# A change to a kernel

A Trainium2 kernel in Tile. Each change is traced through the code before it is run; then its result is given, and at the end why.

## The inputs

From the reference program:

~~~python
D_MODEL = 1024
BATCH = 1
SEQ = 256
DEPTH = 2
HEAD_DIM = 64
NSA_HEADS = 8
NSA_KV_GROUPS = 2
NSA_HPG = NSA_HEADS // NSA_KV_GROUPS
MOBA_HEADS = 8
CMP_STRIDE = 16
CMP_LEN = 2 * CMP_STRIDE
CMP_HIDDEN = 128
SEL_BLOCK = 64
SEL_TOPK = 16
WINDOW = 512
MOBA_BLOCK = 256
MOBA_TOPK = 3
Q_CHUNK = 128
ROPE_THETA = 10000.0
D_FF = -(-8 * D_MODEL // (3 * 256)) * 256
NEG = -1e30
FORCE_SCORE = 1e4
NSA_QW = NSA_HEADS * HEAD_DIM
NSA_KVW = NSA_KV_GROUPS * HEAD_DIM
NSA_GATEW = NSA_HEADS * 3
MOBA_W = MOBA_HEADS * HEAD_DIM
BRANCH_GATEW = 2 * D_MODEL
IN_SPLITS = (NSA_QW, NSA_KVW, NSA_KVW, NSA_KVW, NSA_KVW, NSA_KVW, NSA_KVW, NSA_GATEW, MOBA_W, MOBA_W, MOBA_W, BRANCH_GATEW)
IN_COLS = NSA_QW + 6 * NSA_KVW + NSA_GATEW + 3 * MOBA_W + BRANCH_GATEW
CHUNK = 64
Q_BLOCK = 128
MEM_LEN = 256
NORM_EPS = 1e-6
D_FF_2 = 2816
DIFF_HEADS = 4
DIFF_HEAD_DIM = 64
DIFF_V_DIM = 2 * DIFF_HEAD_DIM
SB_HEADS = 8
SB_HEAD_DIM = 64
A_QK_WIDTH = 2 * DIFF_HEADS * DIFF_HEAD_DIM
def setup_inputs(seed=0):
    out = dict(first_inputs(seed))
    for name, value in second_inputs(seed + 1).items():
        if name != "x":
            out[name + "_2"] = value
    return out
def setup_inputs(seed=0):
    import zlib
    import numpy as np
    out = dict(_drawn_inputs(seed))
    spreads = {}
    factors = {'norm_mix': 8.0,
     'norm_ffn': 5.013,
     'nsa_q_gain': 8.0,
     'nsa_k_gain': 8.0,
     'nsa_cmp_pe': 3.975,
     'moba_q_gain': 8.0,
     'moba_k_gain': 8.0,
     'ffn_norm_2': 3.946,
     'mix_norm_2': 3.044,
     'diff_q_norm_2': 7.067,
     'diff_k_norm_2': 7.668,
     'diff_subln_2': 7.844,
     'mla_q_norm_2': 8.0,
     'mla_kv_norm_2': 8.0,
     'mla_qk_norm_q_2': 8.0,
     'mla_qk_norm_k_2': 8.0,
     'xm_norm_2': 8.0,
     'xm_mem_norm_2': 8.0,
     'xm_q_norm_2': 8.0,
     'xm_k_norm_2': 8.0}
    for name, (base, spread) in spreads.items():
        noise = np.random.default_rng([zlib.crc32(name.encode()), seed]).standard_normal(out[name].shape)
        drawn = base * np.exp(spread * noise) if base else spread * noise
        out[name] = __import__('jax').numpy.asarray(drawn.astype(out[name].dtype))
    for name, factor in factors.items():
        out[name] = (out[name] * factor).astype(out[name].dtype)
    return out
~~~

## The kernel

This version passes the check below. Parts that the changes do not touch are left out, as marked.

~~~python
from collections import deque
from contextlib import ExitStack, nullcontext
import numpy as np
import concourse.bass as bass
import concourse.tile as tile
from concourse import mybir
from concourse.masks import make_identity
F32 = mybir.dt.float32
F32R = mybir.dt.float32r
BF16 = mybir.dt.bfloat16
I32 = mybir.dt.int32
AF = mybir.ActivationFunctionType
ALU = mybir.AluOpType
AX = mybir.AxisListType
PSUM = bass.MemoryType.PSUM
D = 1024
FF = 2816
P = 128
NEG = -1e30
EPS = 1e-6
IN_COLS = 4888
def body(tc, a, out, stop_at=None):
    nc = tc.nc
    V, S, T, G = nc.vector, nc.scalar, nc.tensor, nc.gpsimd
# ... lines 25 to 27 left out
    cp = pool("const", 1)
# ... lines 29 to 33 left out
    pp = pool("pp", 2)
    smp = pool("sm", 4)
    psp = pool("ps", 4, space=PSUM)
    def a4(name, dt=F32):
        return a4p.tile([P, 4, 256], dt, tag="a4", name=name)
    def t4(name, dt=F32):
        return t4p.tile([P, 1024], dt, tag="t4", name=name)
    def t2(name, dt=F32):
        return t2p.tile([P, 512], dt, tag="t2", name=name)
    TAGS = {"sc": "sc", "z": "sc", "yo": "yo", "later": "pt", "cmph": "yo", "cmpo": "yo", "cmpv": "yo"}
    BUFS = {"sc": 2, "pt": 2, "yo": 1, "pj": 3}
    def ps(name, tag=None):
        tag = tag or TAGS.get(name) or ("pt" if name.startswith("pt") else "pj")
        return psp.tile([P, 512], F32, tag=tag, name=name, bufs=BUFS[tag])
    def sm(n, name, dt=F32, bufs=None):
        return smp.tile([P, n], dt, tag=f"{name}{n}", name=name, bufs=bufs or (3 if n < 8 else 2 if n < 32 else 1))
    def bc(ap, axis, shape):
        return ap.unsqueeze(axis).to_broadcast(shape)
    side = deque()
    def run_side(n=1):
        for _ in range(n):
            if side:
                side.popleft()()
    gate = {"left": 0, "act": None, "dve": None}
    def gated_issue(ins):
        return tc.issue_after(ins) if gate["left"] > 0 and ins is not None else nullcontext()
    class W:
        def __init__(self, src, k, n, early=False):
            raw = rawp.tile([P, 2048], F32, tag="raw", name="raw")
            r = raw[:, : k * n].rearrange("p (k n) -> p k n", k=k)
            nc.sync.dma_start(r, src.rearrange("(k p) n -> p k n", p=P))
            self.half, self.parts = k // 2, []
            m = self.half * n
            if not early:
                wh = hlp.tile([P, 2048], F32R, tag="wh", name="wh")
                wl = hlp.tile([P, 2048], F32R, tag="wl", name="wl")
            for i in range(2):
                ks = slice(i * self.half, (i + 1) * self.half)
                if early:
                    pair = [a4("we", F32R).rearrange("p k n -> p (k n)")[:, 0:m] for _ in range(2)]
                else:
                    pair = [y[:, i * m : (i + 1) * m] for y in (wh, wl)]
                hi, lo = [y.rearrange("p (k n) -> p k n", n=n) for y in pair]
                with gated_issue(gate["act"]):
                    S.copy(hi, r[:, ks])
                with gated_issue(gate["dve"]):
                    V.tensor_sub(lo, r[:, ks], hi)
                self.parts.append((hi, lo))
            if not early:
                run_side()
                gate["left"] -= 1
        def h(self, k, sl=slice(None)):
            return self.parts[k // self.half][0][:, k % self.half, sl]
        def l(self, k, sl=slice(None)):
            return self.parts[k // self.half][1][:, k % self.half, sl]
    def drain(gen):
        for _ in gen:
            pass
    def weave(main, fill, ratio):
        due = 0.0
        for w in main:
            due += w * ratio
            while fill is not None and due > 0:
                got = next(fill, None)
                if got is None:
                    fill = None
                else:
                    due -= got
        if fill is not None:
            drain(fill)
    def chain(*gens):
        for g in gens:
            yield from g
# ... lines 107 to 110 left out
        T.matmul(o, lh, rh, start=first, stop=False)
        T.matmul(o, lh, rl, start=False, stop=False)
        T.matmul(o, ll, rh, start=False, stop=last)
    ident = cp.tile([P, P], F32, name="ident")
    make_identity(nc, ident)
    identb = cp.tile([P, P], BF16, name="identb")
    make_identity(nc, identb)
    causal = cp.tile([P, P], BF16, name="causal")
    G.memset(causal, 0.0)
    G.affine_select(out=causal, in_=causal, compare_op=ALU.is_ge, fill=NEG, base=0, pattern=[[-1, P]], channel_multiplier=1)
    chunkm = cp.tile([P, P], BF16, name="chunkm")
    G.memset(chunkm, 0.0)
    G.memset(chunkm[0:64, 64:128], NEG)
# ... lines 124 to 132 stand in the diff
    ntri = cp.tile([P, P], F32, name="ntri")
    G.memset(ntri, -1.0)
    G.affine_select(out=ntri, in_=ntri, compare_op=ALU.is_gt, fill=0.0, base=0, pattern=[[-1, P]], channel_multiplier=1)
    nones = cp.tile([P, P], F32, name="nones")
    G.memset(nones, -1.0)
    ones_f = t2("ones_f")[:, 0:P]
    G.memset(ones_f, 1.0)
    ones = cp.tile([P, P], F32R, name="ones")
# ... lines 141 to 146 stand in the diff
    def rstd1(s0, s1, rows=P):
        m, q, y = sm(1, "rm")[:rows], sm(1, "rq")[:rows], sm(1, "ry")[:rows]
        if s1 is None:
            V.tensor_scalar(m, s0, EPS, None, ALU.add)
        else:
            V.tensor_scalar(m, s0, s1, EPS, ALU.add, ALU.add)
        V.tensor_scalar(y.bitcast(I32), m.bitcast(I32), -0.5, GUESS - 2.0**23 * 13.0 / 27.0 - 2.0**31, ALU.mult, ALU.add)
        f = -ALPHA
        for _ in range(3):
# ... lines 156 to 164 left out
        for _ in range(3):
# ... lines 166 to 208 left out
    def rope_tables(name, g, off, nt, half, rows=P, tag=None, scale=None):
# ... lines 210 to 221 left out
    def head_rstd(srcs, H, d, inv):
        n = len(srcs) * H
        ss = sm(n, "hss")
# ... lines 225 to 229 left out
    def rope_apply(dst, xn, tab, t, H, half, rows=P):
        w = 2 * half
        b = t2("ropeb")[:rows, : H * w].rearrange("p (h s j) -> p h s j", h=H, s=2)
        x4 = xn.rearrange("p h (s j) -> p h s j", s=2)
        d4 = dst.rearrange("p h (s j) -> p h s j", s=2)
        V.tensor_tensor(b[:, :, 0], x4[:, :, 1], bc(tab[:, 1, t, 0], 1, [rows, H, half]), ALU.mult)
        V.tensor_tensor(b[:, :, 1], x4[:, :, 0], bc(tab[:, 1, t, 1], 1, [rows, H, half]), ALU.mult)
        c = tab[:, 0, t].rearrange("p s j -> p (s j)")
        V.tensor_tensor(dst, xn, bc(c, 1, [rows, H, w]), ALU.mult)
        V.tensor_tensor(dst, dst, b.rearrange("p h s j -> p h (s j)"), ALU.add)
# ... lines 240 to 247 stand in the diff
                self.lo = [a4("hTl", F32R) for _ in range(2)]
            xs, g, sh = self.xs, self.g, self.sh
# ... lines 250 to 263 stand in the diff
                p4 = pt.rearrange("p (k q) -> p k q", k=4)
# ... lines 265 to 270 stand in the diff
            return self.hi[k // 4][:, k % 4]
        def hl(self, k):
            return self.lo[k // 4][:, k % 4]
    def gain_tile(src):
        g = t4p.tile([P, 1024], F32, tag="modG", name="gainG", bufs=1)
        bload(g, src)
        return g
# ... lines 278 to 304 left out
    def down(hh, hl, K, src, evac, nxt, tags=("sc", "sc", "yo", "pj")):
        o = [[ps("dn", tags[2 * t + n]) for n in range(2)] for t in range(2)]
        nch = K // 2
        ws = []
        def go(c, w, t, n):
            ts = slice(t * P, (t + 1) * P)
            ns = slice(n * 512, (n + 1) * 512)
            for k in range(2):
                kk = 2 * c + k
                mm3(o[t][n], hh(kk)[:, ts], hl(kk)[:, ts], w.h(k, ns), w.l(k, ns), kk == 0, kk == K - 1)
        for c in range(nch):
            w = W(src[c * 2 * P : (c + 1) * 2 * P], 2, 1024)
            if c < nch - 2:
                for t in range(2):
                    for n in range(2):
# ... lines 320 to 333 stand in the diff
            T.transpose(pt[:, i * P : (i + 1) * P], src[:, i * P : (i + 1) * P], ident)
        p4 = pt[:, : n * P].rearrange("p (k q) -> p k q", k=n)
        S.activation(dst[:, :, t * P : (t + 1) * P], p4, AF.Copy) if scale is None else S.activation(
            dst[:, :, t * P : (t + 1) * P], p4, AF.Copy, scale=scale
        )
    def ffn(hh, hl, gsrc, usrc, dsrc, evac, pre, nxt):
        hid = []
        for j in range(11):
            cs_ = slice(j * 256, (j + 1) * 256)
            wg, wu = pre if j == 0 else (W(gsrc[:, cs_], 8, 256), W(usrc[:, cs_], 8, 256))
# ... lines 344 to 372 left out
    HALVES = ((0, 128), (128, 384))
    def scores(q, k, mask):
        o = ps("sc")
        T.matmul(o[:, 0:128], q[:, 0:128], k[:, 0:128], start=True, stop=False)
        T.matmul(o[:, 0:128], identb, mask, start=False, stop=True)
        T.matmul(o[:, 128:384], q[:, 128:256], k, start=True, stop=False)
        T.matmul(o[:, 256:384], identb, mask, start=False, stop=True)
        return o
    last_exp = [None]
# ... lines 382 to 388 stand in the diff
        V.reciprocal(r, su)
        if mul is not None:
            mul(r)
        return pr, r
    def scale_rows(pr, r, spans):
        for i, (lo, hi) in enumerate(spans):
            V.tensor_scalar(pr[:, lo:hi], pr[:, lo:hi], r[:, i : i + 1], None, ALU.mult)
    def evac(dst, src):
        S.copy(dst, src)
    def prob_T(p3):
        pt = ps("ptp")
        for b in range(3):
            T.transpose(pt[:, b * P : (b + 1) * P], p3[:, b * P : (b + 1) * P], ident)
        dst = pp.tile([P, 384], F32, tag="prT", name="prT", bufs=3)
        evac(dst, pt[:, 0:384])
        return dst
    def pv(o, v0, v1, pT, first=True, last=True):
        T.matmul(o, v0, pT[:, 0:256], start=first, stop=False)
        T.matmul(o[:, 128:256], v1, pT[:, 256:384], start=False, stop=last)
# ... lines 408 to 416 left out
    def attn64(nheads, q, k, v, mask, dst_h, dst_l):
        yo = [None]
        def s_stage(h, _):
            pr, r = softmax(scores(q(h), k(h), mask), HALVES)
            scale_rows(pr, r, HALVES)
            return pr
        def t_stage(h, pr):
            return prob_T(pr)
        def v_stage(h, pT):
            i, p = h % 2, h // 2
            if h % 4 == 0:
                yo[0] = ps("yo")
            pv(yo[0][64 * i : 64 * i + 64, (p % 2) * 256 : (p % 2) * 256 + 256], v(0, h), v(1, h), pT)
            if h % 4 == 3:
                split(dst_h(p - 1), dst_l(p - 1), yo[0].rearrange("p (k q) -> p k q", k=2))
# ... lines 432 to 442 stand in the diff
        yield 1760
    def xk_tile():
        return t4p.tile([P, 4, 256], F32, tag="acc", name="xk", bufs=1)
    def xv_tile():
        return t4p.tile([P, 2, 512], F32, tag="modS", name="xv", bufs=1)
    def mem_k(l, kT):
        hh, hl = memT[l]
        kg = sm(1, "xkg")
        nc.sync.dma_start(kg, a["xm_k_norm_2"][l].rearrange("(p o) -> p o", o=1), allow_slow_non_contiguous=True)
        o = []
        yield from projB(hh, hl, 8, a["xm_w_kv_2"][l][:, 0:512], 512, o)
        raw = copied(o)
        o3 = [x.rearrange("p (h d) -> p h d", h=4) for x in raw]
        r = head_rstd(o3, 4, 128, 1.0 / 128)
        yield LAT
        for t in range(2):
            xn = t2("xn")
            mul_heads(xn.rearrange("p (h d) -> p h d", h=4), o3[t], r[:, 4 * t : 4 * t + 4], 4, 128)
            transposed(kT, xn, 4, t, kg)
            yield 440
# ... lines 463 to 482 left out
    def ada_jobs(l, vecs):
        for v in vecs:
            state = {}
            def part(j, v=v, state=state, l=l):
                if j == 0:
                    state["acc"] = t4p.tile([P, 1024], F32, tag="acc", name="acc", bufs=1)
                    G.memset(state["acc"], 0.0)
                    nc.sync.dma_start(state["acc"][0:1], a["b_ada"][l : l + 1, v * D : (v + 1) * D])
                acc = state["acc"]
                r = t4p.tile([P, 1024], F32, tag="ar", name="ar", bufs=1)
                nc.sync.dma_start(r, ada_row(l, v, j))
                with gated_issue(gate["dve"]):
                    V.scalar_tensor_tensor(acc, r, cs[:, j : j + 1], acc, ALU.mult, ALU.add)
# ... lines 496 to 510 left out
        while (l, v) not in mod:
# ... lines 512 to 517 left out
    def ada_sum(l, v, ah, al, tag=None):
        dst, nb = mod_tile(l, v)
# ... lines 520 to 549 left out
    kT = t4p.tile([P, 4, 256], F32, tag="modg", name="xk0", bufs=1)
    vv = t4p.tile([P, 2, 512], F32, tag="t4", name="xv0")
# ... lines 552 to 558 left out
    def gated(l, v):
        def f(t, n, o):
            ns = slice(n * 512, (n + 1) * 512)
            tmp = t2("gx")
            V.tensor_tensor(tmp, o, gate_of(l, v)[:, ns], ALU.mult)
            V.tensor_tensor(x[t][:, ns], x[t][:, ns], tmp, ALU.add)
        return f
    def mix1(l):
        flush_side(l, 0)
# ... lines 568 to 574 stand in the diff
            angles()
        gv = smp.tile([P, 4, 64], F32, tag="gv", name="gv", bufs=1)
        for i, nm in enumerate(("nsa_q_gain", "nsa_k_gain", "moba_q_gain", "moba_k_gain")):
            bload(gv[:, i], a[nm][l])
        tq, tk, bq, bk = [
            rope_tables(f"r{i}", gv[:, i], 0, 2, 32, tag=f"ropet{i}", scale=(0.125 if i % 2 == 0 else None)) for i in range(4)
        ]
        tkc = rope_tables("rc", gv[:, 1], 64, 1, 32, rows=30, tag="ropetc")
        def queries(src, tab, n, res, pre=()):
# ... lines 584 to 586 left out
            o3 = [y.rearrange("p (h d) -> p h d", h=8) for y in raw]
            r = head_rstd(o3, 8, 64, 1.0 / 64)
            dst = a4(n)
            yield LAT
            for t in range(2):
                xn, q = t2("xn"), t2("qr")
# ... lines 593 to 605 left out
        qkv = {}
        cmp = {}
        drain(queries(win[:, 0:512], tq, "qa", qkv, pre))
        o1 = []
        drain(projB(hh, hl, 8, win[:, 512:1024], 512, o1))
        kvc = [t2p.tile([P, 4, 2, 64], F32, tag="t2", name="kvc") for _ in range(2)]
        vsw = pp.tile([P, 2, 256], F32, tag="vsw", name="vsw", bufs=1)
        ksr = [t2p.tile([P, 256], F32, tag="t2", name="ksr") for _ in range(2)]
# ... lines 614 to 618 left out
        drain(projB(hh, hl, 8, win[:, 1024:1304], 280, o2))
# ... lines 620 to 626 left out
        g4 = gates.rearrange("p (t h b) -> p t h b", t=2, h=8)
# ... lines 628 to 631 left out
        for t in range(2):
            xn = t2("xn")[:, 0:256].rearrange("p (h d) -> p h d", h=4)
# ... lines 634 to 642 left out
        def compress():
# ... lines 644 to 649 left out
            hid = []
            for i, nm in enumerate(("nsa_cmp_k_w1", "nsa_cmp_v_w1")):
# ... lines 652 to 655 left out
                blk = t2p.tile([P, 16, 2, 15], F32, tag="t2", name="blk")
                for g in range(2):
                    for s in range(2):
                        rows = slice(64 * s, 64 * s + 64)
                        base = pt[rows, g * 256 : (g + 1) * 256].rearrange("p (n c s) -> p s c n", s=2, c=8)[:, s]
# ... lines 661 to 677 left out
                S.activation(w, w, AF.Tanh, scale=float(np.float32(np.sqrt(2 / np.pi))))
                V.tensor_scalar(w, w, 0.5, 0.5, ALU.mult, ALU.add)
                V.tensor_tensor(w, w, u, ALU.mult)
                hid.append(w)
                yield 4500
            w2 = smp.tile([P, 2, 64], F32, tag="k128", name="w2", bufs=2)
            nc.sync.dma_start(w2[:, 0], a["nsa_cmp_k_w2"][l])
            nc.sync.dma_start(w2[:, 1], a["nsa_cmp_v_w2"][l])
            o = ps("cmpo")
# ... lines 687 to 697 stand in the diff
            rc = rstd1(kss, None, rows=30)
            V.tensor_scalar(kc, kc, rc, None, ALU.mult)
            kcr = smp.tile([30, 64], F32, tag="k64", name="kcr", bufs=3)
            rope_apply(kcr.unsqueeze(1), kc.unsqueeze(1), tkc, 0, 1, 32, rows=30)
            kcd = smp.tile([30, 2, 64], F32, tag="k128", name="kcd", bufs=2)
            S.copy(kcd, bc(kcr, 1, [30, 2, 64]))
            pt = ps("ptkc")
# ... lines 705 to 711 stand in the diff
            chain(
                queries(win[:, 1304:1816], bq, "qb", qkv),
                values(win[:, 2328:2840], "vb", qkv),
                queries(win[:, 1816:2328], bk, "kb", qkv),
            ),
            FC,
# ... lines 718 to 724 stand in the diff
            def s_stage(u, _):
                h, b = u // 2, u % 2
# ... lines 727 to 764 stand in the diff
        th = [a4("th") for _ in range(4)]
        def branch_gates(js):
            for j in js:
                w = W(win[:, 2840 + j * 256 : 2840 + (j + 1) * 256], 8, 256)
                o = ps("gbr")
                for jj in range(2):
                    f = slice(jj * P, (jj + 1) * P)
# ... lines 772 to 796 left out
        for c in range(2):
            ws = [W(a[n][l][:, c * 512 : (c + 1) * 512], 4, 512) for n in ("w_up_nsa", "w_up_moba")]
            for jj in range(2):
# ... lines 800 to 809 left out
                V.scalar_tensor_tensor(m1, th[c][:, f2], 1.0, o[0], ALU.add, ALU.mult)
                V.scalar_tensor_tensor(m2, th[2 + c][:, f2], 1.0, o[1], ALU.add, ALU.mult)
                V.tensor_tensor(m1, m1, m2, ALU.add)
                S.activation(mh[c][:, f2], m1, AF.Copy, scale=0.5)
                V.scalar_tensor_tensor(ml[c][:, f2], m1, 0.5, mh[c][:, f2], ALU.mult, ALU.subtract)
        flush_side(l, 2)
        down((lambda k: mh[k // 4][:, k % 4]), (lambda k: ml[k // 4][:, k % 4]), 8, a["w_out"][l], gated(l, 2), nxt)
    def ffn1(l):
        flush_side(l, 3)
# ... lines 819 to 825 stand in the diff
        ffn(nrm.hh, nrm.hl, wf[:, 0:FF], wf[:, FF : 2 * FF], a["w_ffn_out"][l], gated(l, 5), pre, nxt)
    def half_add(t, n, o):
        ns = slice(n * 512, (n + 1) * 512)
        V.scalar_tensor_tensor(x[t][:, ns], o, 0.5, x[t][:, ns], ALU.mult, ALU.add)
    def full_add(t, n, o):
        ns = slice(n * 512, (n + 1) * 512)
        V.tensor_tensor(x[t][:, ns], x[t][:, ns], o, ALU.add)
    def ffn2(l, i):
# ... lines 834 to 846 stand in the diff
        bload(gv[:, 1], a["diff_k_norm_2"][0])
        tq = rope_tables("dq", gv[:, 0], 96, 2, 32, tag="ropet0", scale=0.125)
        tk = rope_tables("dk", gv[:, 1], 96, 2, 32, tag="ropet1")
        sub = sm(128, "sub")
        bload(sub, a["diff_subln_2"][0])
        V.tensor_scalar(sub, sub, 0.8, None, ALU.mult)
        lv = t2("lv")[:, 0:256].rearrange("p (a d) -> p a d", a=4)
# ... lines 854 to 865 left out
        def queries(src, tab, n, res, pre=()):
# ... lines 867 to 869 left out
            o3 = [y.rearrange("p (h d) -> p h d", h=8) for y in raw]
            r = head_rstd(o3, 8, 64, 1.0 / 64)
            dst = a4(n)
            yield LAT
            for t in range(2):
                xn, q = t2("xn"), t2("qr")
# ... lines 876 to 888 left out
        def plain(src, n, scale, res):
            o = []
            yield from projB(hh, hl, 8, src, 512, o)
            dst = a4(n)
            for t in range(2):
                xn = t2("xn")
# ... lines 895 to 899 left out
        drain(queries(win[:, 0:512], tq, "qa", res, pre))
        drain(queries(win[:, 512:1024], tk, "ka", res))
        drain(values(win[:, 1024:1536], "va", res))
        yT = [[a4("yh", F32R) for _ in range(2)], [a4("yl", F32R) for _ in range(2)]]
        ods = a4("ods").rearrange("p (t k) q -> p t (k q)", t=2)
        def diff():
            qa, ka, va = res["qa"], res["ka"], res["va"]
            yo = [None]
            def s_stage(h, _):
                rows = slice(64 * (h % 2), 64 * (h % 2) + 64)
# ... lines 910 to 921 left out
            def v_stage(h, pT):
                if h % 2 == 0:
                    yo[0] = ps("yo")
                hs, c = slice(h * P, (h + 1) * P), (h % 2) * 256
                T.matmul(yo[0][:, c : c + 128], pT[:, 0:128], va[:, 0, hs], start=True, stop=True)
                T.matmul(yo[0][:, c + 128 : c + 256], pT[:, 128:256], va[:, 0, hs], start=True, stop=False)
                T.matmul(yo[0][:, c + 128 : c + 256], pT[:, 256:384], va[:, 1, hs], start=False, stop=True)
                if h % 2 == 1:
                    y4 = yo[0].rearrange("p (h t d) -> p t h d", h=2, t=2)
                    S.copy(ods[:, :, (h - 1) * P : (h + 1) * P].rearrange("p t (h d) -> p t h d", h=2), y4)
# ... lines 932 to 940 left out
        def sublayer():
            o3 = [ods[:, t].rearrange("p (h d) -> p h d", h=4) for t in range(2)]
            r = head_rstd(o3, 4, 128, 1.0 / 128)
            for t in range(2):
                xn = t2("xn")
# ... lines 946 to 956 left out
        def stick():
            qb, kb = res["qb"], res["kb"]
            yo, ws, done = [None], [], []
            def s_stage(h, _):
                rows = slice(64 * (h % 2), 64 * (h % 2) + 64)
                q, k = qb[rows, h // 2], kb[rows, h // 2]
                z = ps("z")
                T.matmul(z[:, 0:256], k[:, 0:128], q, start=True, stop=False)
# ... lines 965 to 971 stand in the diff
                    S.activation(e, z3, AF.Abs)
                S.activation(e, e, AF.Exp, scale=-1.0)
                S.activation(e, e, AF.Ln, bias=1.0)
                V.scalar_tensor_tensor(lb, z3, 0.0, e, ALU.min, ALU.subtract)
                V.scalar_tensor_tensor(e, z3, 0.0, e, ALU.max, ALU.add)
                return e, lb
            def l_stage(h, el):
                e, lb = el
                y = ps("later")
# ... lines 981 to 989 left out
            def v_stage(h, w):
                vb = res["vb"]
                p, rows = h // 2, slice(64 * (h % 2), 64 * (h % 2) + 64)
                if h % 4 == 0:
                    yo[0] = ps("yo")
                pv(yo[0][rows, (p % 2) * 256 : (p % 2) * 256 + 256], vb[:, 0, 64 * h : 64 * h + 64], vb[:, 1, 64 * h : 64 * h + 64], w)
                if h % 4 == 3:
                    split(yT[0][1][:, p - 1 : p + 1], yT[1][1][:, p - 1 : p + 1], yo[0].rearrange("p (k q) -> p k q", k=2))
            def scores_only():
                return pipelined(8, (s_stage, lambda h, el: done.append(l_stage(h, el))), (750, 850))
            def outputs():
                for h in range(8):
                    v_stage(h, done[h])
            return scores_only, outputs
        scores_only, outputs = stick()
        weave(scores_only(), chain(sublayer(), values(win[:, 2560:3072], "vb", res)), 1.5)
        xk[l], xv[l] = xk_tile(), xv_tile()
        nc.sync.dma_start(xk[l].rearrange("p k q -> p (k q)"), spill_k)
        nc.sync.dma_start(xv[l].rearrange("p t n -> p (t n)"), spill_v)
        outputs()
        down((lambda k: yT[0][k // 4][:, k % 4]), (lambda k: yT[1][k // 4][:, k % 4]), 8, a["ab_w_out_2"][0], full_add, nxt)
# ... lines 1011 to 1017 stand in the diff
        gq, gkv = gl[:, 0:512], gl[:, 512:768]
        bload(gq, a["mla_q_norm_2"][0])
        bload(gkv, a["mla_kv_norm_2"][0])
        gr = smp.tile([P, 4, 64], F32, tag="gv", name="gr", bufs=1)
        bload(gr[:, 0, 0:32], a["mla_qk_norm_q_2"][0][64:96])
        bload(gr[:, 1, 0:32], a["mla_qk_norm_k_2"][0][64:96])
        tq = rope_tables("mq", gr[:, 0, 0:32], 160, 2, 16, tag="ropet0", scale=mscale)
        tk = rope_tables("mk", gr[:, 1, 0:32], 160, 2, 16, tag="ropet1")
        gc = smp.tile([96, 2], F32, tag="gc", name="gc", bufs=1)
# ... lines 1027 to 1030 left out
        def latent(o, n, g, nm):
            ss = sm(2, "lss")
            for t in range(2):
                junk = t2p.tile([P, 512], F32, tag="junk", name="junk", bufs=1)
# ... lines 1035 to 1038 left out
            for t in range(2):
                xn = t2("xn")
# ... lines 1041 to 1048 left out
        drain(projB(hh, hl, 8, a["mla_w_dq_2"][0], 512, o, pre))
        qh, ql = latent(o, 512, gq, "cq")
        o = []
        drain(projB(hh, hl, 8, a["mla_w_dkv_2"][0], 288, o))
# ... lines 1053 to 1055 left out
        for t in range(2):
            S.copy(kr0[:, 32 * t : 32 * t + 32], o[t][:, 256:288])
            junk = t2p.tile([P, 512], F32, tag="junk", name="junk", bufs=1)
# ... lines 1059 to 1062 left out
        kT, qT = {}, {}
        vv = [a4("vv").rearrange("p k q -> p (k q)") for _ in range(2)]
        def heads_T(dst, src, t, col):
            pt = ps("pth")
            for i in range(4):
                T.transpose(pt[0:96, i * P : (i + 1) * P], src[:, i], ident)
            S.activation(dst[0:96, :, t * P : (t + 1) * P], pt[0:96].rearrange("p (k q) -> p k q", k=4), AF.Copy, scale=gc[:, col : col + 1])
        def kv_group(hg):
            w = W(a["mla_w_ukv_2"][0][:, hg * 512 : (hg + 1) * 512], 2, 512)
            o = [ps("kv") for _ in range(2)]
            for t in range(2):
                ts = slice(t * P, (t + 1) * P)
                for k in range(2):
                    mm3(o[t], kh(k)[:, ts], kl(k)[:, ts], w.h(k), w.l(k), k == 0, k == 1)
                yield 1280
            raw = [t2("kvs")[:, 0:256] for _ in range(2)]
            o3 = []
# ... lines 1080 to 1086 stand in the diff
            for t in range(2):
                sq = t2("sq")[:, 0:256].rearrange("p (h d) -> p h d", h=4)
                S.activation(sq, o3[t], AF.Square)
# ... lines 1090 to 1141 stand in the diff
        V.tensor_scalar(qg, qg, float(np.float32(128**-0.5)), None, ALU.mult)
        yT = [a4("xyh", F32R), a4("xyl", F32R)]
        qT = a4("xq")
        SP = ((0, 256), (256, 512))
        probs = {}
        o = []
        drain(projB(hh, hl, 8, a["xm_w_q_2"][l], 512, o, pre))
        o3 = [y.rearrange("p (h d) -> p h d", h=4) for y in copied(o)]
        r = head_rstd(o3, 4, 128, 1.0 / 128)
        for t in range(2):
            xn = t2("xn")
            mul_heads(xn.rearrange("p (h d) -> p h d", h=4), o3[t], r[:, 4 * t : 4 * t + 4], 4, 128)
            transposed(qT, xn, 4, t, qg)
        def s_stage(h, _):
            sc = ps("sc")
            for t in range(2):
                T.matmul(sc[:, t * 256 : (t + 1) * 256], qT[:, h, t * P : (t + 1) * P], xk[l][:, h], start=True, stop=True)
            mx, su, r = sm(4, "mx")[:, 0:2], sm(4, "su")[:, 0:2], sm(4, "rs")[:, 0:2]
            pr = t2("xp")
# ... lines 1161 to 1166 left out
        def t_stage(h, pr):
# ... lines 1168 to 1171 left out
            pT = a4("xpT").rearrange("p k q -> p (k q)")[:, 0:512]
            evac(pT, pt)
            probs[h] = pT
        fill = None
        if l not in xv:
            xv[l] = xv_tile()
            fill = mem_v(l, xv[l])
        weave(pipelined(4, (s_stage, t_stage), (860, 440)), fill, 2.0)
        for h in range(4):
            yo = ps("yo")
            for kk in range(2):
                T.matmul(yo[:, 0:256], xv[l][:, kk, h * P : (h + 1) * P], probs[h][:, kk * 256 : (kk + 1) * 256], start=(kk == 0), stop=(kk == 1))
            split(yT[0][:, h], yT[1][:, h], yo[:, 0:256])
        down((lambda k: yT[0][:, k]), (lambda k: yT[1][:, k]), 4, a["xm_w_o_2"][l], full_add, nxt)
# ... lines 1186 to 1194 stand in the diff
        except StopIteration:
            pass
    dump()
    st.close()
_INS = [
# ... lines 1200 to 1232 left out
~~~

## The check

Each version is built for the chip and then run in the instruction-level simulator with its race detector on. The run must end, and the outputs must be finite and agree with the reference within bounds. A version can fail by a data race, a semaphore race, a deadlock, NaN or inf, wrong values, a read of memory that it has not written, or a refusal by the build. The simulator fills memory that was never written with NaN and refuses most reads of bytes that still belong to an earlier tile. Tile gives a tile its slot at its first write; tiles of one tag take their slots in the order in which the code first writes them, while other ready work may be reordered; a deadlock over slots is found when the kernel is built. The race detector takes semaphore waits and drains, with what follows from them, as order. Queue order serves between TensorE's matmuls and transposes, except in the row-tile case below; on another engine it does not order a compute instruction's write after an earlier compute instruction's read, whatever the distance. It also counts as data races, when nothing orders them, two engines on one PSUM bank and 32-partition quadrant, reads included; two matmuls from different row tiles of one tiling mode into one bank and quadrant; and two Pool instructions in which different Q7 cores both read or both write the same 16 partitions, the cores being counted from each operand's start partition. A wait on an engine's compute instruction covers its earlier compute instructions. Most reads of SBUF or PSUM bytes last written under another tensor's name are refused, padding included.

## Change 1, to the kernel above

~~~diff
--- before.py
+++ after.py
@@ -124,9 +124,13 @@
     strict = cp.tile([P, P], BF16, name="strict")
     G.memset(strict, 0.0)
     G.affine_select(out=strict, in_=strict, compare_op=ALU.is_gt, fill=NEG, base=0, pattern=[[1, P]], channel_multiplier=-1)
-    cmpm = cp.tile([P, 2, 15], BF16, name="cmpm")
+    cmpm = cp.tile([P, 2, 16], BF16, name="cmpm")
     G.memset(cmpm, 0.0)
-    G.affine_select(out=cmpm, in_=cmpm, compare_op=ALU.is_ge, fill=NEG, base=-31, pattern=[[128, 2], [-16, 15]], channel_multiplier=1)
+    G.affine_select(out=cmpm, in_=cmpm, compare_op=ALU.is_ge, fill=NEG, base=-31, pattern=[[128, 2], [-16, 16]], channel_multiplier=1)
+    headm = cp.tile([P, 8], F32, name="headm")
+    G.memset(headm, 1.0)
+    G.affine_select(out=headm, in_=headm, compare_op=ALU.is_ge, fill=0.0, base=0, pattern=[[-16, 8]], channel_multiplier=1)
+    G.affine_select(out=headm, in_=headm, compare_op=ALU.is_ge, fill=0.0, base=15, pattern=[[16, 8]], channel_multiplier=-1)
     valid = cp.tile([P, 1], F32, name="valid")
     G.memset(valid, 1.0)
     G.affine_select(out=valid, in_=valid, compare_op=ALU.is_ge, fill=0.0, base=-31, pattern=[[0, 1]], channel_multiplier=1)
@@ -141,6 +145,8 @@
     V.tensor_copy(ones, ones_f)
     GUESS = 1597463007.0
     LAT = 3000
+    GN = 0
+    FL = 1.3
     SR = 1 / 1500.0
     FC, FN, FM, NG = 6.0, 0.8, 1.0, 5
     ALPHA = 2.0 ** (-13.0 / 27.0)
@@ -240,8 +246,8 @@
     def mul_heads(dst, src, r, H, d):
         V.tensor_tensor(dst, src, bc(r, 2, [P, H, d]), ALU.mult)
     class Norm:
-        def __init__(self, xs, g, sh=None, fence=True):
-            self.xs, self.g, self.sh, self.fence = xs, g, sh, fence
+        def __init__(self, xs, g, sh=None, fence=True, after=None):
+            self.xs, self.g, self.sh, self.fence, self.after = xs, g, sh, fence, after
         def part(self, t):
             if t == 0:
                 self.hi = [a4("hTh", F32R) for _ in range(2)]
@@ -250,14 +256,15 @@
             ss = sm(2, "nss")
             for j in range(2):
                 junk = t2p.tile([P, 512], F32, tag="junk", name="junk", bufs=1)
-                S.activation(junk, xs[t][:, j * 512 : (j + 1) * 512], AF.Square, scale=1.0 / 32, accum_out=ss[:, j : j + 1])
+                with tc.issue_after(self.after) if self.after is not None else nullcontext():
+                    S.activation(junk, xs[t][:, j * 512 : (j + 1) * 512], AF.Square, scale=1.0 / 32, accum_out=ss[:, j : j + 1])
             r = rstd1(ss[:, 0:1], ss[:, 1:2])
             hn = t4("hn")
             for j in range(2):
                 sl = slice(j * 512, (j + 1) * 512)
-                V.scalar_tensor_tensor(hn[:, sl], xs[t][:, sl], r, g[:, sl], ALU.mult, ALU.mult)
+                scaled = V.scalar_tensor_tensor(hn[:, sl], xs[t][:, sl], r, g[:, sl], ALU.mult, ALU.mult)
                 if sh is not None:
-                    V.tensor_tensor(hn[:, sl], hn[:, sl], sh[:, sl], ALU.add)
+                    scaled = V.tensor_tensor(hn[:, sl], hn[:, sl], sh[:, sl], ALU.add)
                 pt = ps("ptr")
                 for k in range(4):
                     T.transpose(pt[:, k * P : (k + 1) * P], hn[:, j * 512 + k * P : j * 512 + (k + 1) * P], ident)
@@ -265,6 +272,7 @@
                 ts = slice(t * P, (t + 1) * P)
                 act = S.copy(self.hi[j][:, :, ts], p4)
                 dve = V.tensor_sub(self.lo[j][:, :, ts], p4, self.hi[j][:, :, ts])
+            self.scaled = scaled.ins
             if self.fence:
                 gate.update(left=4, act=act.ins, dve=dve.ins)
         def hh(self, k):
@@ -320,14 +328,15 @@
                         go(c, w, t, n)
             else:
                 ws.append((c, w))
-        part = next(nxt) if nxt is not None else None
+        nrm = next(nxt) if nxt is not None else None
         for t in range(2):
             for n in range(2):
                 for c, w in ws:
                     go(c, w, t, n)
-                evac(t, n, o[t][n])
-            if part is not None:
-                part(t)
+                with tc.issue_after(nrm.scaled) if nrm is not None and t == 1 and n >= GN else nullcontext():
+                    evac(t, n, o[t][n])
+            if nrm is not None:
+                nrm.part(t)
     def transposed(dst, src, n, t, scale=None, rows=P):
         pt = ps("ptq")
         for i in range(n):
@@ -382,7 +391,7 @@
     def softmax(o, spans, mul=None):
         n = len(spans)
         mx, su, r = sm(4, "mx")[:, 0:n], sm(4, "su")[:, 0:n], sm(4, "rs")[:, 0:n]
-        pr = pp.tile([P, 416], F32, tag="pr", name="pr", bufs=3)
+        pr = pp.tile([P, 384], F32, tag="pr", name="pr", bufs=3)
         for i, (lo, hi) in enumerate(spans):
             V.tensor_reduce(mx[:, i : i + 1], o[:, lo:hi], AX.X, ALU.max, negate=True)
             last_exp[0] = S.activation(pr[:, lo:hi], o[:, lo:hi], AF.Exp, bias=mx[:, i : i + 1], accum_out=su[:, i : i + 1])
@@ -432,11 +441,11 @@
         return pipelined(nheads, (s_stage, t_stage, v_stage), (750, 330, 640))
     xk, xv = {}, {}
     memT = {}
-    def mem_T(l):
+    def mem_T(l, after=None):
         mem = [t4("mem") for _ in range(2)]
         for t in range(2):
             nc.sync.dma_start(mem[t], a["mem_2"][0, t * P : (t + 1) * P])
-        nrm = Norm(mem, gain_tile(a["xm_mem_norm_2"][l]), fence=False)
+        nrm = Norm(mem, gain_tile(a["xm_mem_norm_2"][l]), fence=False, after=after)
         for t in range(2):
             nrm.part(t)
         memT[l] = nrm.hh, nrm.hl
@@ -568,7 +577,7 @@
         win = a["w_in"][l]
         pre = ahead(win[:, 0:512], 512)
         nrm = Norm(x, mod[(l, 1)], mod[(l, 0)])
-        nxt = yield nrm.part
+        nxt = yield nrm
         hh, hl = nrm.hh, nrm.hl
         ada_jobs(l, [2, 4, 3])
         if l == 0:
@@ -687,11 +696,14 @@
             T.matmul(o[0:30, 0:64], hid[0], w2[:, 0], start=True, stop=True)
             kc = smp.tile([30, 64], F32, tag="k64", name="kc", bufs=3)
             S.copy(kc, o[0:30, 0:64])
-            vc = smp.tile([15, 2, 64], F32, tag="vc", name="vc", bufs=1)
+            cx = a4("cmpx").rearrange("p k n -> p (k n)")
+            vblk, pcT = cx[:, 0:512].rearrange("p (h d) -> p h d", h=8), cx[:, 512:768]
+            hv = cx[:, 768:896].rearrange("p (g r n) -> p g r n", g=2, r=4)
+            V.memset(cx[:, 768:896], 0.0)
+            V.tensor_copy(hv[:, :, :, 0:15], bc(hid[1].rearrange("p (g n) -> p g n", g=2), 2, [P, 2, 4, 15]))
             o = ps("cmpv")
-            for g in range(2):
-                T.matmul(o[0:15, g * 64 : g * 64 + 64], hid[1][:, 15 * g : 15 * g + 15], w2[:, 1], start=True, stop=True)
-            S.copy(vc, o[0:15, 0:128].rearrange("p (g d) -> p g d", g=2))
+            T.matmul(o[:, 0:64], cx[:, 768:896], w2[:, 1], start=True, stop=True)
+            V.tensor_tensor(vblk, bc(o[:, 0:64], 1, [P, 8, 64]), bc(headm, 2, [P, 8, 64]), ALU.mult)
             kq = smp.tile([30, 64], F32, tag="k64", name="kq", bufs=3)
             kss = smp.tile([30, 1], F32, tag="kcss", name="kcss", bufs=1)
             S.activation(kq, kc, AF.Square, scale=0.125, accum_out=kss)
@@ -705,7 +717,40 @@
             T.transpose(pt[:, 0:30], kcd.rearrange("p s d -> p (s d)"), ident[0:30, 0:30])
             kcT = sm(30, "kcT")
             S.copy(kcT, pt[:, 0:30])
-            cmp.update(kcT=kcT, vc=vc)
+            qa = qkv["qa"]
+            e = cx[:, 768:1024]
+            e3 = e.rearrange("p (u n) -> p u n", n=16)
+            e5 = e.rearrange("p (t k s n) -> p t k s n", t=2, k=4, s=2)
+            mx, su = sm(16, "cmx"), sm(16, "csu")
+            m4 = mx.rearrange("p (t k s) -> p t k s", t=2, k=4)
+            for s_ in range(2):
+                rows = slice(64 * s_, 64 * s_ + 64)
+                o = ps("sc")[:, 0:128]
+                T.matmul(o, identb, bc(cmpm, 2, [P, 2, 4, 16]), start=True, stop=False)
+                for t in range(2):
+                    for k in range(4):
+                        c = 64 * t + 16 * k
+                        T.matmul(
+                            o[:, c : c + 15],
+                            qa[rows, k, t * P : (t + 1) * P],
+                            kcT[rows, 15 * (k // 2) : 15 * (k // 2) + 15],
+                            start=False,
+                            stop=(t == 1 and k == 3),
+                        )
+                o4 = o.rearrange("p (t k n) -> p t k n", t=2, k=4)
+                V.tensor_reduce(m4[:, :, :, s_], o4, AX.X, ALU.max)
+                V.tensor_tensor(e5[:, :, :, s_], o4, bc(m4[:, :, :, s_], 3, [P, 2, 4, 16]), ALU.subtract)
+            S.activation(e, e, AF.Exp)
+            V.tensor_reduce(su, e3, AX.X, ALU.add)
+            V.reciprocal(su, su)
+            V.tensor_tensor(su.rearrange("p (t h) -> p t h", t=2), su.rearrange("p (t h) -> p t h", t=2), g4[:, :, :, 0], ALU.mult)
+            V.tensor_tensor(e3, e3, bc(su, 2, [P, 16, 16]), ALU.mult)
+            yield LAT
+            pt = ps("ptpc")
+            for t in range(2):
+                T.transpose(pt[:, t * P : (t + 1) * P], e[:, t * P : (t + 1) * P], ident)
+            S.copy(pcT, pt[:, 0:256])
+            cmp.update(vblk=vblk, pcT=pcT)
             yield 600
         weave(
             compress(),
@@ -718,7 +763,6 @@
         )
         yTa = [a4("yah", F32R), a4("yal", F32R)]
         yTb = [a4("ybh", F32R), a4("ybl", F32R)]
-        CSP = HALVES + ((384, 399), (400, 415))
         def nsa():
             qa = qkv["qa"]
             yo = [None]
@@ -727,38 +771,24 @@
                 g, rows = h // 4, slice(64 * (h % 2), 64 * (h % 2) + 64)
                 q = qa[rows, h // 2]
                 o = scores(q, ksw[rows, 2 * b + g], causal)
-                if b == 1:
-                    for t in range(2):
-                        cs_ = slice(384 + 16 * t, 399 + 16 * t)
-                        T.matmul(o[:, cs_], q[:, t * P : (t + 1) * P], cmp["kcT"][rows, 15 * g : 15 * g + 15], start=True, stop=False)
-                        T.matmul(o[:, cs_], identb, cmpm[:, t], start=False, stop=True)
                 def gate(r):
-                    V.tensor_tensor(r[:, 0:2], r[:, 0:2], g4[:, :, h, 1 + b], ALU.mult)
-                    if b == 1:
-                        V.tensor_tensor(r[:, 2:4], r[:, 2:4], g4[:, :, h, 0], ALU.mult)
-                sp = CSP if b else HALVES
-                pr, r = softmax(o, sp, gate)
-                scale_rows(pr, r, sp)
+                    V.tensor_tensor(r, r, g4[:, :, h, 1 + b], ALU.mult)
+                pr, r = softmax(o, HALVES, gate)
+                scale_rows(pr, r, HALVES)
                 return pr
             def t_stage(u, pr):
-                pT, pcT = prob_T(pr), None
-                if u % 2:
-                    pt = ps("ptpc")
-                    for t in range(2):
-                        T.transpose(pt[0:15, t * P : (t + 1) * P], pr[:, 384 + 16 * t : 399 + 16 * t], ident)
-                    pcT = pp.tile([15, 256], F32, tag="prT", name="pcT", bufs=3)
-                    evac(pcT, pt[0:15, 0:256])
-                return pT, pcT
-            def v_stage(u, st_):
+                return prob_T(pr)
+            def v_stage(u, pT):
                 h, b = u // 2, u % 2
                 g, p, rows = h // 4, h // 2, slice(64 * (h % 2), 64 * (h % 2) + 64)
                 if u % 8 == 0:
                     yo[0] = ps("yo")
                 yy = yo[0][rows, (p % 2) * 256 : (p % 2) * 256 + 256]
                 v = lambda t: vsw[:, t, 128 * b + 64 * g : 128 * b + 64 * g + 64]
-                pv(yy, v(0), v(1), st_[0], first=(b == 0), last=False)
-                if b == 1:
-                    T.matmul(yy, cmp["vc"][:, g], st_[1], start=False, stop=True)
+                pv(yy, v(0), v(1), pT, first=(b == 0), last=False)
+                if u % 4 == 3:
+                    pair = yo[0][:, (p % 2) * 256 : (p % 2) * 256 + 256]
+                    T.matmul(pair, cmp["vblk"][:, h - 1 : h + 1].rearrange("p h d -> p (h d)"), cmp["pcT"], start=False, stop=True)
                 if u % 8 == 7:
                     split(yTa[0][:, p - 1 : p + 1], yTa[1][:, p - 1 : p + 1], yo[0].rearrange("p (k q) -> p k q", k=2))
             return pipelined(16, (s_stage, t_stage, v_stage), (850, 440, 850))
@@ -819,7 +849,7 @@
         wf = a["w_ffn_in"][l]
         pre = [W(wf[:, c : c + 256], 8, 256, early=True) for c in (0, FF)]
         nrm = Norm(x, mod[(l, 4)], mod[(l, 3)])
-        nxt = yield nrm.part
+        nxt = yield nrm
         ada_jobs(l, [5])
         if l == 0:
             ada_jobs(1, [1, 0])
@@ -834,13 +864,13 @@
         g, u = a["ffn_w_gate_2"][l, i], a["ffn_w_up_2"][l, i]
         pre = [W(w[:, 0:256], 8, 256, early=True) for w in (g, u)]
         nrm = Norm(x, gain_tile(a["ffn_norm_2"][l, i]))
-        nxt = yield nrm.part
+        nxt = yield nrm
         ffn(nrm.hh, nrm.hl, g, u, a["ffn_w_down_2"][l, i], half_add, pre, nxt)
     def diff_stick(l):
         win = a["ab_w_in_2"][0]
         pre = ahead(win[:, 0:512], 512)
         nrm = Norm(x, gain_tile(a["mix_norm_2"][l]))
-        nxt = yield nrm.part
+        nxt = yield nrm
         hh, hl = nrm.hh, nrm.hl
         gv = smp.tile([P, 4, 64], F32, tag="gv", name="gv", bufs=1)
         bload(gv[:, 0], a["diff_q_norm_2"][0])
@@ -965,7 +995,7 @@
                 T.matmul(z[:, 0:128], identb, strict, start=False, stop=True)
                 T.matmul(z[:, 256:384], k[:, 128:256], q[:, 128:256], start=True, stop=False)
                 T.matmul(z[:, 256:384], identb, strict, start=False, stop=True)
-                e = pp.tile([P, 416], F32, tag="pr", name="sbe", bufs=3)[:, 0:384]
+                e = pp.tile([P, 384], F32, tag="pr", name="sbe", bufs=3)[:, 0:384]
                 lb = t2("lb")[:, 0:384]
                 z3 = z[:, 0:384]
                 with tc.issue_after(pre.ins):
@@ -1011,7 +1041,7 @@
     def mla(l):
         pre = ahead(a["mla_w_dq_2"][0], 512)
         nrm = Norm(x, gain_tile(a["mix_norm_2"][l]))
-        nxt = yield nrm.part
+        nxt = yield nrm
         hh, hl = nrm.hh, nrm.hl
         mscale = float(np.float32(96**-0.5))
         gl = t4p.tile([P, 1024], F32, tag="modg", name="gl", bufs=1)
@@ -1080,7 +1110,7 @@
             for t in range(2):
                 o4 = o[t].rearrange("p (h d) -> p h d", h=4)
                 r4 = raw[t].rearrange("p (h d) -> p h d", h=4)
-                S.copy(r4, o4[:, :, 0:64])
+                kq["last"] = S.copy(r4, o4[:, :, 0:64])
                 S.copy(vv[t].rearrange("p (h d) -> p h d", h=16)[:, 4 * hg : 4 * hg + 4], o4[:, :, 64:128])
                 o3.append(r4)
             ss = sm(8, "mss")
@@ -1090,52 +1120,79 @@
                 V.tensor_reduce(ss[:, 4 * t : 4 * t + 4], sq, AX.X, ALU.add)
                 V.tensor_scalar(ss[:, 4 * t : 4 * t + 4], ss[:, 4 * t : 4 * t + 4], krs[:, t : t + 1], None, ALU.add)
             r = rstd(ss, 8, 1.0 / 96)
-            kT[hg] = a4("kT")
-            yield LAT
+            kns = []
             for t in range(2):
                 kn = t2("kn")[:, 0:384].rearrange("p (h d) -> p h d", h=4)
                 rt = r[:, 4 * t : 4 * t + 4]
                 mul_heads(kn[:, :, 0:64], o3[t], rt, 4, 64)
                 V.tensor_tensor(kn[:, :, 64:96], bc(kr[:, 32 * t : 32 * t + 32], 1, [P, 4, 32]), bc(rt, 2, [P, 4, 32]), ALU.mult)
-                heads_T(kT[hg], kn, t, 1)
-                yield 440
+                kns.append(kn)
+            kq[("k", hg)] = kns
         def q_group(hg):
             o = []
             yield from projB(qh, ql, 4, a["mla_w_uq_2"][0][:, hg * 384 : (hg + 1) * 384], 384, o)
             o3 = [y.rearrange("p (h d) -> p h d", h=4) for y in copied(o, 384)]
             r = head_rstd(o3, 4, 96, 1.0 / 96)
-            qT[hg] = a4("qT")
-            yield LAT
-            for t in range(2):
-                xn, q = t2("xn")[:, 0:384].rearrange("p (h d) -> p h d", h=4), t2("qr")[:, 0:128].rearrange("p (h d) -> p h d", h=4)
-                mul_heads(xn, o3[t], r[:, 4 * t : 4 * t + 4], 4, 96)
-                rope_apply(q, xn[:, :, 64:96], tq, t, 4, 16)
-                V.tensor_copy(xn[:, :, 64:96], q)
-                heads_T(qT[hg], xn, t, 0)
+            for t in range(2):
+                q = t2("qr")[:, 0:128].rearrange("p (h d) -> p h d", h=4)
+                mul_heads(o3[t], o3[t], r[:, 4 * t : 4 * t + 4], 4, 96)
+                rope_apply(q, o3[t][:, :, 64:96], tq, t, 4, 16)
+                V.tensor_copy(o3[t][:, :, 64:96], q)
+            kq[("q", hg)] = o3
+        def turned(which, hg):
+            dst = a4(which + "T")
+            for t in range(2):
+                heads_T(dst, kq[(which, hg)][t], t, 0 if which == "q" else 1)
                 yield 440
-        yT = [[a4("yh", F32R) for _ in range(2)], [a4("yl", F32R) for _ in range(2)]]
+            heads[(which, hg)] = dst
+        kq, heads, yT = {}, {}, {}
+        def ahead_of(hg):
+            if hg + 1 < 4:
+                yield from q_group(hg + 1)
+            yield from turned("q", hg)
+            if hg + 1 < 4:
+                yield from kv_group(hg + 1)
+            yield from turned("k", hg)
+        def fill():
+            for hg in range(1, 4):
+                yield from ahead_of(hg)
+            xk[l] = xk_tile()
+            yield from mem_T(l, kq["last"].ins)
+            yield from mem_k(l, xk[l])
         drain(q_group(0))
         drain(kv_group(0))
-        for hg in range(4):
-            main = attn64(
-                4,
-                lambda h, hg=hg: qT[hg][0:96, h],
-                lambda h, hg=hg: kT[hg][0:96, h],
-                lambda t, h: vv[t][:, 256 * hg + 64 * h : 256 * hg + 64 * h + 64],
+        drain(ahead_of(0))
+        filler = fill()
+        def need(hg):
+            while ("k", hg) not in heads:
+                next(filler)
+            return hg
+        def q_of(h):
+            return heads[("q", need(h // 4))][0:96, h % 4]
+        def dst(part):
+            def f(p):
+                if p // 4 not in yT:
+                    yT[p // 4] = a4("yh", F32R), a4("yl", F32R)
+                return yT[p // 4][part][:, p % 4 : p % 4 + 2]
+            return f
+        weave(
+            attn64(
+                16,
+                q_of,
+                lambda h: heads[("k", h // 4)][0:96, h % 4],
+                lambda t, h: vv[t][:, 64 * h : 64 * h + 64],
                 chunkm,
-                lambda p: yT[0][hg // 2][:, 2 * (hg % 2) : 2 * (hg % 2) + 2],
-                lambda p: yT[1][hg // 2][:, 2 * (hg % 2) : 2 * (hg % 2) + 2],
-            )
-            if hg < 3:
-                weave(main, chain(kv_group(hg + 1), q_group(hg + 1)), 1.2)
-            else:
-                xk[l] = xk_tile()
-                weave(main, chain(mem_T(l), mem_k(l, xk[l])), 1.7)
-        down((lambda k: yT[0][k // 4][:, k % 4]), (lambda k: yT[1][k // 4][:, k % 4]), 8, a["mla_w_o_2"][0], full_add, nxt)
+                dst(0),
+                dst(1),
+            ),
+            filler,
+            FL,
+        )
+        down((lambda k: yT[k // 4][0][:, k % 4]), (lambda k: yT[k // 4][1][:, k % 4]), 8, a["mla_w_o_2"][0], full_add, nxt)
     def cross(l):
         pre = ahead(a["xm_w_q_2"][l], 512)
         nrm = Norm(x, gain_tile(a["xm_norm_2"][l]))
-        nxt = yield nrm.part
+        nxt = yield nrm
         hh, hl = nrm.hh, nrm.hl
         qg = sm(1, "xqg")
         nc.sync.dma_start(qg, a["xm_q_norm_2"][l].rearrange("(p o) -> p o", o=1), allow_slow_non_contiguous=True)
@@ -1186,9 +1243,9 @@
     phases = [f(l) for l in range(2) for f in (mix1, ffn1)]
     for l in range(2):
         phases += [ffn2(l, 0), (diff_stick if l == 0 else mla)(l), cross(l), ffn2(l, 1)]
-    part = next(phases[0])
-    part(0)
-    part(1)
+    first = next(phases[0])
+    first.part(0)
+    first.part(1)
     for cur, nxt in zip(phases, phases[1:] + [None]):
         try:
             cur.send(nxt)
~~~

### Trace

1. Hunks in order.
- `cmpm` widens to [P,2,16]; new constant `headm` [P,8].
- Constants `GN`, `FL`.
- `Norm` gains `after` and `scaled`; the Square activations may be queued behind `after`.
- `down` receives the Norm object; `evac` at t=1 is queued behind `nrm.scaled`.
- Tag "pr" shrinks from 416 to 384 columns; `mem_T` takes `after`.
- `compress`: new a4 tile `cx` holding `vblk`, `pcT`, `hv`, `e`; one "cmpv" matmul; compressed scores in two "sc" tiles; transposes in "ptpc".
- `nsa`: compressed spans removed; one full-width matmul per head pair into "yo".
- Phases yield `nrm`.
- `mla`: reordered generators, one 16-head `attn64`, lazy `yT`, longer lives for "kn" and the `copied` tiles.

2. Masks. `headm` keeps p-16h>=0 and 15+16h-p>=0, so head h owns partitions 16h..16h+15. `cmpm` keeps p+128t-16n-31>=0. For n=15, t=1, p=127: 127+128-240-31=-16, so the pad column is always NEG. Both sequences are memset then select, all on GpSimd on the same partitions.

3. `hv` and `vblk`. `V.memset(cx[:, 768:896], 0.0)` writes all 128 columns before the copy fills n=0..14. Column index is g*64+r*16+n = 16h+n with h=4g+r. The matmul gives o[16h+n, 0:64], the value of block n in group h//4, zero for n=15. `vblk[p,h,:]` = o[p,:]*headm[p,h]: one PSUM input, one SBUF input, legal for VectorE. `vblk` fills cx[:,0:512] before `v_stage` reads it.

4. Does `e` overwrite `hv` too early? `e = cx[:, 768:1024]` overlaps `hv`. The cmpv matmul reads those bytes earlier in the code, in the same tile, so Tile orders the VectorE write after it. s_=0 and s_=1 together write all 256 columns before `S.activation(e, e, AF.Exp)`.

5. Mask matmul operand. `cmpm` is [P,2,16]; `bc(cmpm, 2, [P,2,4,16])` unsqueezes to [P,2,1,16] and broadcasts to 128 columns in order (t,k,n), matching c=64t+16k. The moving operand has steps 16, 0, 1 within the partition; both inputs are bf16. The Trainium skill does not say whether a zero step is refused there; this stays a possible refusal.

6. Accumulation in `o`. The mask matmul has `start=True` and writes all 128 partitions and columns 0:128, setting those bits. Score matmuls: (t,k)=(0,0) columns 0:15, (0,3) 48:63, (1,0) 64:79, (1,3) 112:127, all `start=False`, all add. Head index is 2k+s_, its group (2k+s_)//4 = k//2, matching `kcT[rows, 15*(k//2):...]`. `kcd` duplicates the key in both halves, so either `rows` is valid.

7. Row tiles. Each s_ takes its own `ps("sc")`, so rows 0:64 and rows 64:128 write different tiles. With bufs=2 the two tiles hold different slots or the second waits for the release of the first, which follows its VectorE readers. The K=128 mask matmul belongs to another tiling mode than the K=64 ones, and the race rule names row tiles of one mode only. This is the access the loop was shaped around, and the per-s_ tile closes it.

8. Softmax values. -1e30 plus a small score stays -1e30 in fp32. For t=0, p<31 all 16 columns equal -1e30, the max is -1e30, differences are 0, exp is 1, the sum is 16: finite. The old code gave 1/15 weights there and relied on the gate being zero; `valid` has the same base -31, and the lines applying it to `g4` (620 to 631) are left out. Layout (t,k,s,n) equals (t,h,n), so `su` as (t h) lines up with `g4[:, :, :, 0]`. `mx` and `su` use tags "cmx16", "csu16", each slice of them written before it is read.

9. Transposes. `e[:, tP:(t+1)P]` is [token, 16h+n]; `pcT` becomes [16h+n, 128t+token], 256 columns in cx[:,512:768], disjoint from `vblk` and `e`.

10. Written-bits in "yo". u=0: h=0, rows 0:64, columns 0:256, `start=True` clears the bank on quadrants 0 and 1. u=1 adds. u=2: h=1, rows 64:128, `start=True` clears quadrants 2 and 3 only. The Trainium skill, "PSUM — Partial Sum Buffer", states that the clear covers the bank on the quadrants written and leaves data in place. At u=3 bits of columns 0:256 are set on all four quadrants, so `pair` adds. u=4: h=2, columns 256:512, clears bits of the finished pair 0 but not its data. u=7 adds on 256:512, then `split` reads the whole bank. u=8..15 repeat with p=2,3. The lhsT `vblk[:, h-1:h+1]` puts head h-1 on partitions 0:64 and head h on 64:128, matching `rows`. All these matmuls have K=128 from partition 0, so queue order serves. Groups of even heads now get `stop` only through the wider matmul at u%4==3, which covers their region.

11. `down`. `nrm.scaled` is set at the end of `part(0)`, which runs before t=1. `evac(1,n)` on VectorE is queued behind part(0)'s last scaling, which reads x[0], PSUM-free inputs and `hn`. That instruction is earlier in the code and needs nothing from x[1]; the edge points backward and forms no cycle. `nxt` None gives `nullcontext`.

12. `mla` order. Before attention: q_group(0), kv_group(0), q_group(1), turned q0, kv_group(1), turned k0. `need(1)` at h=4 advances `filler` through q_group(2), turned q1, kv_group(2), turned k1; `scores(q(h), k(h), mask)` evaluates `q_of` first, so `heads[("k",1)]` exists. Can `need` hit StopIteration? `heads[("k",3)]` is set on the resume after the last yield, and `mem_T` yields afterwards, so no. `vv` columns 64h for h=0..15 match writes at 4hg+h, made one group ahead. `dst`: h=3 gives p-1=0, chunks 0:2; h=7 chunks 2:4; h=11 `yT[1]` 0:2; h=15 2:4. `down` reads `yT[k//4][part][:, k%4]`, all written. `kq` is bound before any generator that uses it runs.

13. Slots. Tag "t2" now holds, across a whole projection, two query tiles and two "kn" tiles per group: during kv_group(hg+1) live are q(hg+1) 2, kn(hg) 2 and raw 2, beside sq and then the new kn tiles. Tag "a4" in mla holds norm 4 (released early), cq and ckv parts, `vv` 2, qT/kT for two groups, `yT` up to 4, then mem hT 4. In mix1 `cx` adds one a4 tile live until u=15, beside qa, ksw, qb, kb, vb, hT 4, yTa 2, th. The pool sizes (lines 29 to 33) are left out, so no total can be formed. In `compress` the two "sc" tiles are released by VectorE readers that depend only on earlier code.

14. `after` edge. `kq["last"]` is the ScalarE copy in kv_group(3), traced before `mem_T`; the Squares are queued behind an earlier instruction of the same engine.

15. Weighing. No printed line shows a certain fault. Possible ones, by order met: a refusal of the broadcast moving operand, then a slot deadlock on "t2" or "a4", whose sizes are unseen. The riskiest new access is the score matmuls from two row tiles, closed by `o = ps("sc")[:, 0:128]` inside the s_ loop. The forecast is a pass, with moderate confidence.

Verdict before the run: it passes the check (chance of passing: 62 in 100).

### Result

The version passed the check.

## Why change 1 passed

A near version failed with a data race:

~~~text
PsumBankConflict: PSUM bank conflict (core 0): PE WRITE(sc_1423) and the earlier PE WRITE(sc_1423) both use PSUM bank 5, partitions 0-31, and nothing orders them: the earlier instruction is PE instruction #633 and engine PE is only synchronized with PE instructions through #632. PSUM collision: two Tensor Engine matmuls from different row tiles (stationary operands at SBUF partitions 0 and 64, tiling mode 64x128) write the same PSUM bank quadrant (partitions 0-127 and 0-127) without ordering. The PE array runs different row tiles of one tiling mode concurrently; on trn2 this is NRT error 1004 (PSUM_COLLISION) at 4 or more fp32 columns per matmul and silently wrong sums at 1-2 columns.
[cut]
~~~

From that version to this one:

~~~diff
--- before.py
+++ after.py
@@ -719,22 +719,26 @@
             S.copy(kcT, pt[:, 0:30])
             qa = qkv["qa"]
-            o = ps("sc")
-            T.matmul(o[:, 0:256], identb, bc(cmpm, 2, [P, 2, 8, 16]), start=True, stop=False)
-            for t in range(2):
-                for h in range(8):
-                    rows, c = slice(64 * (h % 2), 64 * (h % 2) + 64), 128 * t + 16 * h
-                    T.matmul(
-                        o[:, c : c + 15],
-                        qa[rows, h // 2, t * P : (t + 1) * P],
-                        kcT[rows, 15 * (h // 4) : 15 * (h // 4) + 15],
-                        start=False,
-                        stop=(t == 1 and h == 7),
-                    )
-            o3 = o[:, 0:256].rearrange("p (u n) -> p u n", n=16)
             e = cx[:, 768:1024]
             e3 = e.rearrange("p (u n) -> p u n", n=16)
+            e5 = e.rearrange("p (t k s n) -> p t k s n", t=2, k=4, s=2)
             mx, su = sm(16, "cmx"), sm(16, "csu")
-            V.tensor_reduce(mx, o3, AX.X, ALU.max)
-            V.tensor_tensor(e3, o3, bc(mx, 2, [P, 16, 16]), ALU.subtract)
+            m4 = mx.rearrange("p (t k s) -> p t k s", t=2, k=4)
+            for s_ in range(2):
+                rows = slice(64 * s_, 64 * s_ + 64)
+                o = ps("sc")[:, 0:128]
+                T.matmul(o, identb, bc(cmpm, 2, [P, 2, 4, 16]), start=True, stop=False)
+                for t in range(2):
+                    for k in range(4):
+                        c = 64 * t + 16 * k
+                        T.matmul(
+                            o[:, c : c + 15],
+                            qa[rows, k, t * P : (t + 1) * P],
+                            kcT[rows, 15 * (k // 2) : 15 * (k // 2) + 15],
+                            start=False,
+                            stop=(t == 1 and k == 3),
+                        )
+                o4 = o.rearrange("p (t k n) -> p t k n", t=2, k=4)
+                V.tensor_reduce(m4[:, :, :, s_], o4, AX.X, ALU.max)
+                V.tensor_tensor(e5[:, :, :, s_], o4, bc(m4[:, :, :, s_], 3, [P, 2, 4, 16]), ALU.subtract)
             S.activation(e, e, AF.Exp)
             V.tensor_reduce(su, e3, AX.X, ALU.add)
~~~

The most exposed place is the new compressed-score block in `compress`. Its matmuls take `qa[rows, ...]` as the stationary operand with K=64, starting at partition 0 for even heads and 64 for odd heads.

The near version put all of them into one `o = ps("sc")`, with `rows` following `h % 2`. Consecutive matmuls therefore came from different row tiles and wrote partitions 0-127 of one bank. The message names this: both writes are to `sc_1423`, with stationary operands at partitions 0 and 64, tiling mode 64x128. The rule, stated in the message and in the Trainium skill, "PSUM — Partial Sum Buffer", is that two row tiles of one mode may not write one bank and quadrant unordered; disjoint columns do not help. The message gives error 1004 from 4 columns up, and these matmuls write 15.

This version moves `o = ps("sc")[:, 0:128]` inside `for s_ in range(2)` and fixes `rows` per trip. The 8 score matmuls into each tile share one row tile, so queue order serves. Two live PSUM tiles hold different banks, and a reused slot waits for its VectorE readers. The same separation protects `scores`, which takes a fresh `ps("sc")` per call. The matmuls into "yo" start at partition 0 with K=128. A chip run: not run.

The trace in hindsight. Step 7 decided it: the `ps("sc")` taken per `s_` separates the two row tiles, the fault that the near version hit. Step 10's "Groups of even heads now get `stop` only through the wider matmul" is too narrow: `nsa` calls `pv` with `last=False` for every head, so odd heads also get `stop` only there. Step 11 misstates what the last scaling reads: with `sh` it reads `hn` and `sh`, not x[0]; without `sh` it reads x[0], `r` and `g` and only writes `hn`. Its conclusion of no cycle stands. The result settles step 5's doubt, as the build accepted the zero-step `bc(cmpm, 2, [P, 2, 4, 16])` operand, and step 13's, as no slot deadlock arose on "t2" or "a4". Resting on left-out lines: step 8 (the gate by `valid`), step 13 (pool sizes, and the guess that `copied` uses "t2"), step 12 (the bodies of `projB` and `pipelined`).

To carry over. When a change batches K=64 matmuls of several heads into one PSUM tile, check the start partition of each stationary operand. Matmuls of one tiling mode from partitions 0 and 64 that would write the same output quadrants of one PSUM bank need different banks, as separate PSUM tiles give, or a wait or an explicit drain between them, even when their columns are disjoint.
